# A change to a kernel

A Trainium2 kernel in raw Bass. Each change is traced through the code before it is run; then its result is given, and at the end why.

## The inputs

From the reference program:

~~~python
D_MODEL = 1024
BATCH = 1
SEQ = 256
DEPTH = 1
POOL_WINDOWS = (2, 4, 8, 16)
POOL_GROUPS = len(POOL_WINDOWS)
POOL_GROUP_DIM = D_MODEL // 8
POOL_WIDTH = POOL_GROUPS * POOL_GROUP_DIM
DN_HEAD_DIM = 128
DN_HEADS = D_MODEL // 128
DN_WIDTH = DN_HEADS * DN_HEAD_DIM
CONV_WIDTH = 4
CHUNK = 64
FFN_HIDDEN = ((8 * D_MODEL // 3) + 127) // 128 * 128
N_SUBLAYERS = 3
RMS_EPS = 1e-6
L2_EPS = 1e-6
MIX_IN_SIZES = (POOL_WIDTH, DN_WIDTH, DN_WIDTH, DN_WIDTH, DN_WIDTH, DN_HEADS, DN_HEADS, D_MODEL, D_MODEL)
MIX_IN_WIDTH = int(sum(MIX_IN_SIZES))
MIX_IN_SPLITS = tuple(int(s) for s in np.cumsum(MIX_IN_SIZES)[:-1])
DEPTH_2 = 2
N_ATTN_HEADS = 8
ATTN_HEAD_DIM = 64
ATTN_WIDTH = N_ATTN_HEADS * ATTN_HEAD_DIM
MOBA_BLOCK = 256
MOBA_TOPK = 3
Q_CHUNK = 16
CONV_WIDTH_2 = 512
CONV_K = 3
N_BRANCH = 2
SPLIT_SIZES = (ATTN_WIDTH, ATTN_WIDTH, ATTN_WIDTH, CONV_WIDTH_2, CONV_WIDTH_2, CONV_WIDTH_2, D_MODEL, D_MODEL)
IN_COLS = sum(SPLIT_SIZES)
PEER_HEADS = 8
def setup_inputs(seed=0):
    out = dict(first_inputs(seed))
    for name, value in second_inputs(seed + 1).items():
        if name != "x":
            out[name + "_2"] = value
    return out
def setup_inputs(seed=0):
    import zlib
    import numpy as np
    out = dict(_drawn_inputs(seed))
    spreads = {}
    factors = {'ada_b': 2.9, 'dn_norm_g': 3.818, 'norm2_g_2': 2.827, 'final_g_2': 2.902}
    for name, (base, spread) in spreads.items():
        noise = np.random.default_rng([zlib.crc32(name.encode()), seed]).standard_normal(out[name].shape)
        drawn = base * np.exp(spread * noise) if base else spread * noise
        out[name] = __import__('jax').numpy.asarray(drawn.astype(out[name].dtype))
    for name, factor in factors.items():
        out[name] = (out[name] * factor).astype(out[name].dtype)
    return out
~~~

## The kernel

This version passes the check below. Parts that the changes do not touch are left out, as marked.

~~~python
from contextlib import ExitStack
import numpy as np
import concourse.bass as bass
from concourse import mybir
ALU = mybir.AluOpType
ACT = mybir.ActivationFunctionType
F32 = mybir.dt.float32
F32R = mybir.dt.float32r
BF16 = mybir.dt.bfloat16
U32 = mybir.dt.uint32
AX = mybir.AxisListType.X
P = 128
T = 256
TT = T // P
D = 1024
DT = D // P
# ... lines 17 to 19 left out
NPOOL = len(POOL_WINDOWS)
PADP = 16
# ... lines 22 to 26 left out
LAYERS = 2
# ... lines 28 to 35 left out
UNIT = 1024
# ... lines 37 to 47 left out
U_L2 = U_FFN2 + N_FFN
O_QK, O_V, O_REST, O_AP, O_CP, O_OUT, O_WQ, O_SK, O_PEER = 0, 8, 12, 40, 44, 48, 56, 72, 74
N_L2 = O_PEER + 2 * NKEYS
N_UNITS = U_L2 + LAYERS * N_L2
# ... lines 52 to 58 stand in the diff
def _layout():
    at = 0
    for name, n in (("c", 8), ("c2", 8), ("ada_b", N_ADA1), ("b_ada2", LAYERS * N_ADA2), ("norm_g", 24),
                    ("final_g", 8), ("conv_w", CONV * 24), ("pool_scale", 4), ("dn_g", 1), ("a_log", 8),
# ... lines 63 to 66 left out
N_PAR = _layout()
# ... lines 68 to 77 left out
def _layout2():
    at = 0
    for name, n in (("upto", 128), ("future", 128), ("levels", LEVELS * 128), ("inv_count", NPOOL * T),
# ... lines 81 to 84 left out
N_K2 = _layout2()
N_SMALLW = 8 * 16 + NPOOL * 128
ARENA = T * NKEYS
K2_AT = ARENA - N_K2 - N_SMALLW
EXTRA = 3328
def build(nc, weights, ada_weights, params, const1, const2, smallw, out):
    with ExitStack() as ctx:
        def sb(name, shape, dt=F32):
            return ctx.enter_context(nc.sbuf_tensor(name, shape, dt))
        sems = {}
        def sem(name):
            if name not in sems:
                sems[name] = ctx.enter_context(nc.semaphore(name))
            return sems[name]
        ring = sb("ring", [P, RING, UNIT])
        x_t = sb("x_t", [P, DT, T])
        w_hi = sb("w_hi", [P, 2, UNIT], F32R)
        w_lo = sb("w_lo", [P, 2, UNIT], F32R)
        h_hi = sb("h_hi", [P, DT, T], F32R)
        h_lo = sb("h_lo", [P, DT, T], F32R)
        act_hi = sb("act_hi", [P, 2, T], F32R)
        act_lo = sb("act_lo", [P, 2, T], F32R)
        arena = sb("arena", [P, ARENA])
        extra = sb("extra", [P, EXTRA])
        par = sb("par", [P, N_PAR])
        k1 = sb("k1", [P, N_K1])
        mod = sb("mod", [P, N_ADA1 + LAYERS * N_ADA2])
        nscale = sb("nscale", [P, 7 * 8])
# ... lines 113 to 115 left out
        acc = ctx.enter_context(nc.psum_tensor("acc", [P, 4, 512], F32))
        st = ctx.enter_context(nc.psum_tensor("st", [P, 4, 512], F32))
        acc_t = acc[:, :, :].rearrange("p b (u t) -> p (b u) t", u=2)
        def pc(name, i=0, n=None):
            at, size = _COLS[name]
            return par[:, at + i:at + i + (size - i if n is None else n)]
# ... lines 122 to 136 left out
        upto, future = k2c("upto"), k2c("future")
# ... lines 138 to 140 left out
        sw_at = K2_AT + N_K2
# ... lines 142 to 146 left out
        ada_ring = ar(ARENA // 2, ADA_RING, UNIT)
# ... lines 148 to 150 left out
        nh = ar(23816, DT, T)
# ... lines 152 to 209 left out
        experts = arena[:, :].rearrange("p (n t) -> p n t", t=T)
        half1 = ARENA // 2
        qq = ar(0, 16, T)
        scores = ar(half1, 32, NKEYS)
# ... lines 214 to 232 left out
        ada_landed = [sem(f"ada_landed{s}") for s in range(ADA_RING)]
        ada_taken = sem("ada_taken")
        ada_piece = sem("ada_piece")
        ada_diag = sem("ada_diag")
# ... lines 237 to 239 left out
        def landed_count(u, i=None, per=0):
            assert per % RING == 0
            n = 16 * (u // RING + 1)
            return n if i is None else i * (16 * (per // RING)) + n
        def plus(i, per, n):
            return n if i is None else i * per + n
        stage_done = sem("stage_done")
        def stage(eng, n):
            eng.drain().then_inc(stage_done, 1)
            eng.wait_ge(stage_done, 4 * n)
# ... lines 250 to 257 left out
        ST = {}
# ... lines 259 to 264 left out
        def quarter(banks, r):
            return banks[:, r // 2, (r % 2) * T:(r % 2) * T + T]
        def shift1(s):
            return mod[:, 24 * s:24 * s + 8]
        def scale1(s):
            return mod[:, 24 * s + 8:24 * s + 16]
        def gate1(s):
            return mod[:, 24 * s + 16:24 * s + 24]
        def mod2(l, k):
            at = N_ADA1 + N_ADA2 * l + 8 * k
            return mod[:, at:at + 8]
# ... lines 276 to 281 stand in the diff
                for s in range(RING):
                    sp.wait_ge(taken, i * RING + (s + 1 - RING))
                    sp.dma_start(ring[:, s, :],
                                 weights[bass.ds(i * RING + s, 1), :, :].rearrange("a p n -> p (a n)"))\
                      .then_inc(landed[s], 16)
        @block.scalar
        def _(eng):
# ... lines 289 to 296 stand in the diff
                    eng.wait_ge(used, plus(i, per, nth(u - 2)))
                nc_a.activation(w_hi[:, u % 2, :], ring[:, u % RING, :], ACT.Copy).then_inc(hi_ready, 1)
            def step(u, i=None, per=0):
                if u + 2 < N_UNITS:
                    hi(u + 2, i, per)
                else:
                    eng.wait_ge(used, nth(u))
            def steps(u, n):
                for k in range(n):
                    step(u + k)
            def split(name, before, src, n):
                for half in range(2):
                    t = slice(half * n // 2, (half + 1) * n // 2)
                    eng.wait_ge(sem(name + "_full"), before + half + 1)
                    nc_a.activation(h_hi[:, t, :], src[:, t, :], ACT.Copy).then_inc(sem(name + "_hi"), 1)
            def norm(n, m=None):
                eng.wait_ge(sem("sumsq"), n + 1)
                nc_a.activation(std, st[:, 3, 0:T], ACT.Sqrt, scale=1.0 / D, bias=kc("eps")).then_inc(sem("std"), 1)
                if m is not None:
                    split("norm", 2 * m, nh, DT)
            eng.wait_ge(sem("par_in"), 16)
            eng.wait_ge(sem("k1_in"), 16)
            nc_a.activation(sc[:, :], pc("c"), ACT.Silu).then_inc(sem("silu_c"), 1)
            hi(U_FFN1)
# ... lines 321 to 326 stand in the diff
                    nc_a.activation(gate_s[:, b, :], st[:, b, 0:T], ACT.Silu).then_inc(sem("silu_gate"), 1)
                def upper(j, i=None):
                    eng.wait_ge(sem("act"), plus(i, 4, FT * f + j + 1))
                    nc_a.activation(act_hi[:, j % 2, :], act[:, j % 2, :], ACT.Copy).then_inc(sem("act_hi"), 1)
                def body(j, i=None, per=0):
                    silu((j + 1) % 2)
                    step(base + 3 + 3 * j, i, per)
                    upper(j + 1, i)
                    step(base + 4 + 3 * j, i, per)
                    step(base + 5 + 3 * j, i, per)
                step(base)
                silu(0)
                step(base + 1)
                upper(0)
                step(base + 2)
# ... lines 342 to 347 left out
            norm(1, 1)
            for p in range(14):
                steps(U_MIX + 2 * p, 2)
                src = st[:, p % 4, :].rearrange("p (u t) -> p u t", u=2)
                if p < 2:
                    dst = xp[:, 2 * p:2 * p + 2, PADP:PADP + T]
                else:
                    dst = qkv_raw[:, 2 * (p - 2):2 * (p - 1), 3:3 + T]
                nc_a.activation(dst, src, ACT.Copy).then_inc(sem("proj_out"), 1)
# ... lines 357 to 361 left out
            for p in range(14, 26):
                steps(U_MIX + 2 * p, 2)
# ... lines 364 to 369 left out
                dst = (z_s, g_pool, g_dn)[m // 4][:, 2 * (m % 4):2 * (m % 4) + 2, :]
                src = st[:, p % 4, :].rearrange("p (u t) -> p u t", u=2)
                nc_a.activation(dst, src, ACT.Silu if m < 4 else ACT.Sigmoid).then_inc(sem("proj_out"), 1)
            eng.wait_ge(sem("ba_psum"), 1)
            ba_ps = acc[:, 0, 0:32].rearrange("p (c n) -> p c n", n=16)
# ... lines 375 to 385 left out
            steps(U_POOLP, 4)
# ... lines 387 to 399 left out
            for q in range(6):
                eng.wait_ge(sem("tok_t"), q + 1)
                for j in range(4):
                    n = 4 * q + j
                    src = acc[:, q % 4, j * 128:(j + 1) * 128]
# ... lines 405 to 416 left out
            def out_of(dst, src, name):
                nc_a.activation(dst, src.rearrange("p (a b) -> p a b", b=128), ACT.Copy).then_inc(sem(name), 1)
# ... lines 419 to 421 left out
            for g in range(2):
                eng.wait_ge(sem("s1_psum"), g + 1)
                out_of(s1[:, 4 * g:4 * g + 4, :], acc[:, 2 + g, :], "s1")
            for g in range(2):
                eng.wait_ge(sem("vn1_psum"), g + 1)
                out_of(v_new[:, 8 + 4 * g:12 + 4 * g, :], acc[:, g, :], "vn1")
# ... lines 428 to 437 left out
            steps(U_DNP, 8)
            split("merged", 0, merged, 8)
            steps(U_MIXO, 8)
# ... lines 441 to 443 left out
            norm(3)
            stage(eng, ST["final1"])
            for l in range(LAYERS):
                U = U_L2 + N_L2 * l
                norm(4 + 2 * l, 3 + 2 * l)
                for p in range(20):
                    steps(U + O_QK + 2 * p, 2)
                    src = st[:, p % 4, :].rearrange("p (u t) -> p u t", u=2)
                    if p < 4:
                        dst = qk2[:, 2 * p:2 * p + 2, :]
                    elif p < 6:
                        dst = vt[:, 2 * p - 8:2 * p - 6, :]
                    elif p < 12:
                        dst = bch[:, 2 * p - 12:2 * p - 10, :]
                    else:
                        dst = (ga2, gc2)[(p - 12) // 4][:, 2 * ((p - 12) % 4):2 * ((p - 12) % 4) + 2, :]
                    nc_a.activation(dst, src, ACT.Copy if p < 12 else ACT.Sigmoid).then_inc(sem("proj2"), 1)
                stage(eng, ST[f"proj{l}"])
                eng.wait_ge(sem("v_tok"), l + 1)
                nc_a.activation(v2, acc[:, 0:2, :], ACT.Copy).then_inc(sem("v2"), 1)
                for h in range(AH):
# ... lines 465 to 472 left out
                    nc_a.activation(pt_b[b], acc[:, b, 0:384], ACT.Copy).then_inc(sem("pt"), 1)
                for m in range(2):
                    eng.wait_ge(sem("pv"), 8 * l + 4 * m + 4)
                    nc_a.activation(h_hi[:, 2 * m:2 * m + 2, :], acc[:, 2 + m, :].rearrange("p (u t) -> p u t", u=2),
# ... lines 477 to 480 left out
                steps(U + O_AP, 8)
                split("mrg2", 2 * l, mrg2, 8)
                steps(U + O_OUT, 8)
                stage(eng, ST[f"out{l}"])
                norm(5 + 2 * l, 4 + 2 * l)
                for p in range(8):
                    steps(U + O_WQ + 2 * p, 2)
                    nc_a.activation(qq[:, 2 * p:2 * p + 2, :], st[:, p % 4, :].rearrange("p (u t) -> p u t", u=2),
                                    ACT.Copy).then_inc(sem("qq"), 1)
                for u in range(2):
                    for t in range(TT):
                        for half in range(2):
                            if (t, half) == (1, 1):
                                step(U + O_SK + u)
                            else:
                                eng.wait_ge(sem("sk"), 6 * l + 3 * u + 2 * t + half + 1)
                            nc_a.activation(scores[:, 16 * t + 8 * u + 4 * half:16 * t + 8 * u + 4 * half + 4, :],
                                            acc[:, 2 * t + half, :].rearrange("p (a b) -> p a b", b=128), ACT.Copy)\
                                .then_inc(sem("scores"), 1)
                stage(eng, ST[f"wq{l}"])
                base = U + O_PEER
                n_key = NKEYS * l
                def gelu_of(n, i=None):
                    dst = experts[:, n, :] if i is None else \
                        experts[:, bass.ds(i * 4 + n, 1), :].rearrange("p a t -> p (a t)")
                    nc_a.activation(dst, st[:, n % 2, 0:T], ACT.Gelu_apprx_tanh).then_inc(sem("gelu"), 1)
                def u_half(first):
                    step(base + first)
                    with eng.Fori(0, HALF // 4 - 1) as i:
                        for k in range(4):
                            gelu_of(first + k, i)
                            step(base + first + k + 1, i, 4)
                    for n in range(first + HALF - 4, first + HALF):
                        gelu_of(n)
                        if n + 1 < first + HALF:
                            step(base + n + 1)
# ... lines 517 to 525 left out
                def upper(n, i=None):
                    src = experts[:, n, :] if i is None else \
                        experts[:, bass.ds(i * 4 + n, 1), :].rearrange("p a t -> p (a t)")
                    nc_a.activation(act_hi[:, n % 2, :], src, ACT.Copy).then_inc(sem("gated_hi"), 1)
                def v_half(first):
                    v_base = base + NKEYS
                    upper(first)
                    upper(first + 1)
                    with eng.Fori(0, HALF // 4 - 1) as i:
                        for k in range(4):
                            eng.wait_ge(used, plus(i, 4, nth(v_base + first + k)))
                            upper(first + k + 2, i)
                            step(v_base + first + k, i, 4)
                    for n in range(first + HALF - 4, first + HALF):
                        if n + 2 < first + HALF:
                            eng.wait_ge(used, nth(v_base + n))
                            upper(n + 2)
                        step(v_base + n)
# ... lines 544 to 547 left out
            norm(8)
        @block.vector
        def _(eng):
# ... lines 551 to 553 left out
            def lo(u, i=None, per=0):
                eng.wait_ge(hi_ready, plus(i, per, nth(u)))
                v.tensor_tensor(w_lo[:, u % 2, :], ring[:, u % RING, :], w_hi[:, u % 2, :], ALU.subtract)\
                    .then_inc(taken, 1)
            def step(u, i=None, per=0):
                if u + 2 < N_UNITS:
                    lo(u + 2, i, per)
                else:
                    eng.wait_ge(used, nth(u))
            def steps(u, n):
                for k in range(n):
                    step(u + k)
            def split(name, before, src, n, at=0):
                for half in range(2):
                    t = slice(half * n // 2, (half + 1) * n // 2)
                    eng.wait_ge(sem(name + "_hi"), before + half + 1)
                    v.tensor_tensor(h_lo[:, t, :], src[:, t, :], h_hi[:, t, :], ALU.subtract)\
                        .then_inc(sem(name + "_lo"), 1)
            def norm(n, a, b, dst, m=None):
                v.tensor_tensor(nh, x_t[:, :, :], x_t[:, :, :], ALU.mult).then_inc(sem("sq"), 1)
                eng.wait_ge(sem("std"), n + 1)
                link(v.reciprocal(rstd, std))
                for t in range(DT):
                    ins = v.scalar_tensor_tensor(out=dst[:, t, :], in0=x_t[:, t, :], scalar=a[:, t:t + 1], in1=rstd,
                                                 op0=ALU.mult, op1=ALU.mult)
                if b is None:
                    ins.then_inc(sem("normed"), 1)
                    return
                link(ins)
                for t in range(DT):
                    ins = v.tensor_scalar(dst[:, t, :], dst[:, t, :], b[:, t:t + 1], None, ALU.add)
                    if t % 4 == 3:
                        ins.then_inc(sem("norm_full"), 1)
                split("norm", 2 * m, nh, DT)
            def mac(q, k, sums, i=None):
                n = 8 * q + k
                vec = sc if q < N_ADA1 // 8 else pc("c2")
                w = ada_ring[:, n % ADA_RING, :]
                eng.wait_ge(ada_landed[n % ADA_RING], plus(i, 16 * (8 // ADA_RING), 16 * (n // ADA_RING + 1)))
                if k == 0:
                    ins = v.tensor_scalar(sums, w, vec[:, k:k + 1], None, ALU.mult)
                else:
                    eng.wait_ge(ada_taken, plus(i, 8, n))
# ... lines 597 to 616 stand in the diff
                                            in1=pc("norm_g", 8 * s, 8), op0=ALU.add, op1=ALU.mult))
            def scale2_of(l, k):
                at = 24 + 16 * l + 8 * k
                link(v.scalar_tensor_tensor(out=nscale[:, at:at + 8], in0=mod2(l, 3 * k + 1), scalar=1.0,
                                            in1=pc(("n1g2", "n2g2")[k], 8 * l, 8), op0=ALU.add, op1=ALU.mult))
            eng.wait_ge(sem("par_in"), 16)
            eng.wait_ge(sem("silu_c"), 1)
            eng.wait_ge(sem("k1_in"), 16)
            for q in range(Q_FFN[0]):
                for k in range(8):
                    mac(q, k, part[:, q % 2, :])
                    if k == 3 and q > 0:
                        take_block(q - 1, st[:, 2 * ((q - 1) % 2):, :])
            lo(U_FFN1)
            lo(U_FFN1 + 1)
            take_block(Q_FFN[0] - 1, st[:, 2 * ((Q_FFN[0] - 1) % 2):, :])
            add_bias(0, Q_FFN[0])
            scale1_of(0)
            eng.wait_ge(sem("x_in"), 16)
            stage(eng, ST["ada"])
            def add_to_x(gate):
                for t in range(DT):
                    ins = v.scalar_tensor_tensor(out=x_t[:, t, :], in0=acc_t[:, t, :], scalar=gate[:, t:t + 1],
                                                 in1=x_t[:, t, :], op0=ALU.mult, op1=ALU.add)
                link(ins)
            def ffn(f):
                norm((0, 2)[f], nscale[:, 16 * f:16 * f + 8], shift1(2 * f), nh, (0, 2)[f])
                base = (U_FFN1, U_FFN2)[f]
                def mult(j, i=None):
                    eng.wait_ge(sem("silu_gate"), plus(i, 4, FT * f + j + 1))
                    b = j % 2
                    v.tensor_tensor(act[:, b, :], gate_s[:, b, :], st[:, 2 + b, 0:T], ALU.mult).then_inc(sem("act"), 1)
                def lower(j, i=None):
                    eng.wait_ge(sem("act_hi"), plus(i, 4, FT * f + j + 1))
                    b = j % 2
                    v.tensor_tensor(act_lo[:, b, :], act[:, b, :], act_hi[:, b, :], ALU.subtract)\
                        .then_inc(sem("act_lo"), 1)
                q0 = Q_FFN[f]
                def body(j, i=None, per=0):
                    t, k = max(j - 1, 0) // 4, (j - 1) % 4
                    sums = part_ffn[:, t, :] if i is None else \
                        part_ffn[:, bass.ds(i * 1 + t, 1), :].rearrange("p a n -> p (a n)")
                    step(base + 2 + 3 * j, i, per)
                    if j > 0:
# ... lines 661 to 672 stand in the diff
                lower(0)
                for j in range(5):
                    body(j)
                with eng.Fori(0, (FT - 6) // 4) as i:
                    for j in range(4):
                        body(5 + j, i, 12)
                take_block(q0 + 4, st[:, 2:4, :])
                add_bias(q0, q0 + 5)
                link(v.tensor_scalar(half_gate[:, 8 * f:8 * f + 8], gate1(2 * f), 0.5, None, ALU.mult))
                step(base + N_FFN - 1)
# ... lines 683 to 687 left out
            norm(1, nscale[:, 8:16], shift1(1), nh, 1)
# ... lines 689 to 703 left out
            for p in range(26):
                steps(U_MIX + 2 * p, 2)
# ... lines 706 to 708 left out
            ba_ps = acc[:, 0, 0:32].rearrange("p (c n) -> p c n", n=16)
# ... lines 710 to 724 left out
            steps(U_POOLP, 4)
# ... lines 726 to 732 left out
            for m in range(8):
                eng.wait_ge(sem("rn_b"), m + 1)
                v.tensor_tensor(qkv[:, 2 * m:2 * m + 2, :], qkv[:, 2 * m:2 * m + 2, :],
                                acc[:, m % 4, :].rearrange("p (u t) -> p u t", u=2), ALU.mult)\
# ... lines 737 to 787 left out
            for m in range(4):
                eng.wait_ge(sem("rno_b"), m + 1)
                o2 = o_t[:, 2 * m:2 * m + 2, :]
                link(v.scalar_tensor_tensor(out=o2, in0=o2, scalar=pc("dn_g"),
                                            in1=acc[:, m, :].rearrange("p (u t) -> p u t", u=2),
# ... lines 793 to 798 left out
            steps(U_DNP, 8)
# ... lines 800 to 805 left out
            steps(U_MIXO, 8)
# ... lines 807 to 810 left out
            norm(3, pc("final_g"), None, x_t)
            scale2_of(0, 0)
            stage(eng, ST["final1"])
            for l in range(LAYERS):
                U = U_L2 + N_L2 * l
                norm(4 + 2 * l, nscale[:, 24 + 16 * l:32 + 16 * l], mod2(l, 0), nh, 3 + 2 * l)
                for k in range(40):
                    step(U + O_QK + k)
                    if l == 0:
                        mac(Q_PROJ + k // 8, k % 8, part[:, (Q_PROJ + k // 8) % 2, :])
                        if k % 8 == 2 and k > 8:
                            q = Q_PROJ + k // 8 - 1
                            take_block(q, acc[:, 2 * (q % 2):, :])
# ... lines 824 to 851 left out
                for m in range(2):
                    eng.wait_ge(sem("y_hi"), 2 * l + m + 1)
                    v.tensor_tensor(h_lo[:, 2 * m:2 * m + 2, :], acc[:, 2 + m, :].rearrange("p (u t) -> p u t", u=2),
                                    h_hi[:, 2 * m:2 * m + 2, :], ALU.subtract)
# ... lines 856 to 870 stand in the diff
                v.tensor_tensor(gc2, acc_t, gc2, ALU.mult).then_inc(sem("acc_free"), 1)
                eng.wait_ge(sem("acc_free"), 2 * l + 2)
                for half in range(2):
                    t = slice(4 * half, 4 * half + 4)
                    v.tensor_tensor(mrg2[:, t, :], mrg2[:, t, :], gc2[:, t, :], ALU.add).then_inc(sem("mrg2_full"), 1)
                split("mrg2", 2 * l, mrg2, 8)
# ... lines 877 to 891 stand in the diff
                def pace(n):
                    paced["work"] += n
                    while paced["units"] < HALF and paced["work"] >= PACE * (paced["units"] + 1):
                        step(base + paced["units"])
                        paced["units"] += 1
                def top16(src, vals, places, n, width):
                    for half in range(2):
                        at = slice(8 * half, 8 * half + 8)
                        for k in range(n):
                            ins = v.max(vals[:, k, at], src[:, k, :])
                            pace(width)
                        link(ins)
                        for k in range(n):
                            ins = v.max_index(places[:, k, at], vals[:, k, at], src[:, k, :])
                            pace(width)
                        link(ins)
                        if half == 0:
                            for k in range(n):
                                ins = v.match_replace(src[:, k, :], vals[:, k, at], src[:, k, :], -3.4028234e38)
# ... lines 911 to 958 left out
                def build(half, g, i=None):
                    n = 2 * TURNS * l + TURNS * half + g
                    if g > 0:
                        eng.wait_ge(sem("g_psum"), plus(i, 2, n))
                    at = slice(GROUP * g, GROUP * g + GROUP) if i is None else                         bass.ds(i * (2 * GROUP) + GROUP * g, GROUP)
                    for k, dst, numbers in ((1, hot_r, kc("iota")[:, HALF * half:HALF * half + HALF]),
                                            (0, hot_l, kc("iota"))):
                        width = NKEYS if k == 0 else HALF
                        v.tensor_tensor(dst, selt[:, k, at].unsqueeze(2).to_broadcast([P, GROUP, width]),
                                        numbers.unsqueeze(1).to_broadcast([P, GROUP, width]), ALU.is_equal)                            .then_inc(sem("hot_l" if k == 0 else "hot_eq"), 1)
                def multiply(half, g, i=None):
                    n = 2 * TURNS * l + TURNS * half + g
                    eng.wait_ge(sem("g_psum"), plus(i, 2, n + 1))
                    at = slice(GROUP * g, GROUP * g + GROUP) if i is None else                         bass.ds(i * (2 * GROUP) + GROUP * g, GROUP)
# ... lines 973 to 975 left out
                def lower(n, i=None):
                    eng.wait_ge(sem("gated_hi"), plus(i, 4, NKEYS * l + n + 1))
                    src = experts[:, n, :] if i is None else                         experts[:, bass.ds(i * 4 + n, 1), :].rearrange("p a t -> p (a t)")
                    v.tensor_tensor(act_lo[:, n % 2, :], src, act_hi[:, n % 2, :], ALU.subtract)                        .then_inc(sem("gated_lo"), 1)
# ... lines 980 to 986 left out
                def u_turn(half, g, i=None):
                    u = base + HALF + 2 * g
                    step(u, i, 4)
                    build(half, g, i)
                    step(u + 1, i, 4)
                    if g > 0:
                        multiply(half, g - 1, i)
                def v_turn(half, g, i=None):
                    u = base + NKEYS + 2 * g
                    if g < TURNS - 1:
                        lower(2 * g + 2, i)
                    step(u, i, 4)
                    build(half, g, i)
                    if g < TURNS - 1:
                        lower(2 * g + 3, i)
                    step(u + 1, i, 4)
# ... lines 1003 to 1007 left out
                lower(0)
                lower(1)
# ... lines 1010 to 1012 left out
                lower(HALF)
                lower(HALF + 1)
                with eng.Fori(0, HALF // 4 - 1) as i:
                    for k in range(4):
                        lower(HALF + k + 2, i)
                        step(v_base + HALF + k, i, 4)
                for n in range(NKEYS - 4, NKEYS):
                    if n + 2 < NKEYS:
                        lower(n + 2)
                    step(v_base + n)
                add_to_x(mod2(l, 5))
                stage(eng, ST[f"peer_d{l}"])
            norm(8, pc("final_g2"), None, nh)
        @block.gpsimd
# ... lines 1027 to 1050 stand in the diff
            for buf in (xp, pool_a, pool_b):
                ins = g.memset(buf[:, :, 0:PADP], 0.0)
            link(ins)
            eng.wait_ge(sem("proj_out"), 2)
            src = xp
            for k in range(NPOOL):
                dst = (pool_a, pool_b)[k % 2]
                w = 1 << k
                link(g.tensor_tensor(dst[:, k:NPOOL, PADP:PADP + T], src[:, k:NPOOL, PADP:PADP + T],
                                     src[:, k:NPOOL, PADP - w:PADP + T - w], ALU.add))
                src = dst
            eng.wait_ge(sem("k2_in"), 16)
# ... lines 1063 to 1073 left out
                    eng.wait_ge(sem("lv_x"), 4 * (lv - 1))
                g.tensor_tensor(off_t[lv % 2], a_t, level_mask[:, lv, :].unsqueeze(1).to_broadcast([P, 16, P]),
                                ALU.mult).then_inc(sem("lv_off"), 1)
            for name in ("mix_solve", "mix_state", "mix_o", "mix_out"):
# ... lines 1078 to 1094 stand in the diff
                    t, s = r // 2, r % 2
                    eng.wait_ge(sem("place"), 4 * l + r + 1)
                    hv = hot[:, s, :].rearrange("p (g k a) -> p g k a", k=TOPK, a=TOPK)
                    g.tensor_tensor(hv, hv, tif5[:, 8 * t:8 * t + 8, s, :].unsqueeze(2)
                                    .to_broadcast([P, 8, TOPK, TOPK]), ALU.mult).then_inc(sem("place_key"), 1)
                stage(eng, ST[f"peer_a{l}"])
                def weigh(half, n, i=None):
                    eng.wait_ge(sem("hot_eq"), plus(i, 1, 2 * TURNS * l + TURNS * half + n + 1))
                    at = slice(GROUP * n, GROUP * n + GROUP) if i is None else bass.ds(i * GROUP + GROUP * n, GROUP)
# ... lines 1104 to 1111 left out
            eng.dma_start(out, nh.rearrange("p a t -> p (a t)")).then_inc(sem("out"), 16)
            eng.wait_ge(sem("out"), 16)
        @block.tensor
        def _(eng):
            mm = nc.tensor.matmul
            def product(u, dst, hi_t, lo_t, i=None, per=0, first=False, last=False, shared=False):
                eng.wait_ge(hi_ready, plus(i, per, nth(u)))
                for t in range(DT):
                    w = w_hi[:, u % 2, t * P:(t + 1) * P]
                    start = first and (t == 0 if shared else t % 2 == 0)
                    mm(dst(t), w, hi_t(t), start=start, stop=False, skip_group_check=True)
                    mm(dst(t), w, lo_t(t), start=False, stop=False, skip_group_check=True)
                eng.wait_ge(taken, plus(i, per, u + 1))
                for t in range(DT):
                    ins = mm(dst(t), w_lo[:, u % 2, t * P:(t + 1) * P], hi_t(t), start=False,
                             stop=last and (t == DT - 1 or not shared), skip_group_check=True)
                ins.then_inc(used, 1)
            def norm(m=None):
                n = norm_count[0]
                norm_count[0] += 1
                eng.wait_ge(sem("sq"), n + 1)
                for t in range(DT):
                    ins = mm(st[:, 3, 0:T], ones, nh[:, t, :], start=t == 0, stop=t == DT - 1)
                ins.then_inc(sem("sumsq"), 1)
                if m is not None:
                    eng.wait_ge(sem("norm_lo"), 2 * m + 2)
            norm_count = [0]
            def piece(q, r, dst, sums, i=None):
                eng.wait_ge(ada_taken, plus(i, 8, 8 * q + 8))
                mm(dst, ones, sums, start=True, stop=True, skip_group_check=True).then_inc(ada_piece, 1)
            def total(q, banks, reused=True):
                if reused:
                    eng.wait_ge(ada_diag, 4 * (q - 1))
                for r in range(4):
                    piece(q, r, quarter(banks, r), part[:, q % 2, r * T:(r + 1) * T])
            eng.wait_ge(sem("k1_in"), 16)
            for q in range(Q_FFN[0]):
                total(q, st[:, 2 * (q % 2):, :], reused=q >= 2)
            eng.wait_ge(sem("zrow"), 1)
            stage(eng, ST["ada"])
            def clear_acc():
                for b in range(4):
                    mm(acc[:, b, :], zrow[0:1, :], zrow[0:1, :].unsqueeze(1).to_broadcast([1, 4, P]), start=True, stop=False,
                       skip_group_check=True)
            def accumulate(u, b, i=None, per=0, last=False):
                product(u, lambda t: acc_t[:, t, :], lambda t: act_hi[:, b, :], lambda t: act_lo[:, b, :],
                        i, per, last=last)
            def tile(dst, u, i=None, per=0):
                product(u, lambda t: dst, lambda t: h_hi[:, t, :], lambda t: h_lo[:, t, :], i, per,
                        first=True, last=True, shared=True)
            def ffn(f):
# ... lines 1163 to 1168 left out
                q0 = Q_FFN[f]
                def body(j, i=None, per=0):
                    if j > 4:
                        t, r = (j - 1) // 4 - 1, (j - 1) % 4
                        sums = part_ffn[:, t, r * T:(r + 1) * T] if i is None else \
# ... lines 1174 to 1176 left out
                    eng.wait_ge(sem("act_lo"), plus(i, 4, FT * f + j + 1))
# ... lines 1178 to 1190 left out
            def pairs(base, n, sem_name, before, behind=None):
                for p in range(n):
                    if p >= 4:
                        eng.wait_ge(sem(sem_name), before + p - 3)
                    for k in range(2):
                        tile(st[:, p % 4, k * T:(k + 1) * T], base + 2 * p + k)
                        if behind is not None:
                            behind(2 * p + k)
            norm(1)
            pairs(U_MIX, 26, "proj_out", 0)
            eng.wait_ge(sem("sw_in"), 16)
# ... lines 1202 to 1207 left out
            def kmajor(base, n, at=0, waits=None, behind=None):
                for k in range(n):
                    if waits is not None:
# ... lines 1211 to 1223 left out
            eng.wait_ge(sem("k2_in"), 16)
# ... lines 1225 to 1254 left out
            for q in range(6):
                if q >= 4:
                    eng.wait_ge(sem("tok_out"), q - 3)
                for j in range(4):
                    n = 4 * q + j
                    src = qkv[:, 16 + n % 8, (n // 8) * P:(n // 8 + 1) * P] if n < 16 else qkv[:, 8 + n - 16, 0:P]
# ... lines 1261 to 1316 left out
            for m in range(4):
                for k in range(2):
                    ins = mm(acc[:, m, k * T:(k + 1) * T], select[0:8, 2 * m + k, :], rn[0:8, :],
# ... lines 1320 to 1327 left out
            norm()
            stage(eng, ST["final1"])
            for l in range(LAYERS):
                U = U_L2 + N_L2 * l
                norm(3 + 2 * l)
                def behind_proj(k):
                    if l == 0 and k % 8 == 1 and k > 8:
                        q = Q_PROJ + k // 8 - 1
                        total(q, acc[:, 2 * (q % 2):, :])
                pairs(U + O_QK, 20, "proj2", 20 * l, behind_proj)
# ... lines 1338 to 1346 left out
                def values_of(h):
# ... lines 1348 to 1351 left out
                    nc.tensor.transpose(acc[:, b, 0:128], p_b[b][:, 0, 0:128], ident)
                    nc.tensor.transpose(acc[:, b, 128:256], p_b[b][:, 1, 0:128], ident)
                    nc.tensor.transpose(acc[:, b, 256:384], p_b[b][:, 1, 128:256], ident)\
# ... lines 1355 to 1357 left out
                    o = acc[64 * b:64 * b + 64, 2 + m // 2, (m % 2) * T:(m % 2) * T + T]
# ... lines 1359 to 1362 left out
                for t in range(TT):
                    for n in range(4):
                        ins = nc.tensor.transpose(acc[:, t, n * P:(n + 1) * P], vt[:, n, t * P:(t + 1) * P], ident)
                ins.then_inc(sem("v_tok"), 1)
                scores_of(0)
                eng.wait_ge(sem("v2"), l + 1)
                for h in range(AH):
                    if h + 1 < AH:
# ... lines 1371 to 1391 stand in the diff
                    eng.wait_ge(taken, n_u + 1)
                    for t in range(TT):
                        for half in range(2):
                            if u == 1:
                                eng.wait_ge(sem("scores"), 8 * l + 2 * t + half + 1)
                            for k in range(4):
                                n = 4 * half + k
                                for part_ in (w_hi, w_lo):
                                    w = part_[:, n_u % 2, n * P:(n + 1) * P].bitcast(F32)
                                    ins = mm(acc[:, 2 * t + half, k * P:(k + 1) * P],
# ... lines 1402 to 1407 stand in the diff
                def u_tile(n, i=None):
                    if n_key + n >= 2:
                        eng.wait_ge(sem("gelu"), plus(i, 4, n_key + n - 1))
                    tile(st[:, n % 2, 0:T], base + n, i, 4)
# ... lines 1412 to 1424 left out
                def token_gates(half, g, i=None):
                    n = 2 * TURNS * l + TURNS * half + g
                    eng.wait_ge(sem("hot_l"), plus(i, 2, n + 1))
                    eng.wait_ge(sem("hot_r"), plus(i, 2, n + 1))
                    if n >= 2:
                        eng.wait_ge(sem("g_mult"), plus(i, 2, n - 1))
# ... lines 1431 to 1446 left out
                def v_unit(n, i=None):
                    eng.wait_ge(sem("gated_lo"), plus(i, 4, n_key + n + 1))
                    accumulate(base + NKEYS + n, n % 2, i, 4, last=n == NKEYS - 1)
# ... lines 1450 to 1460 left out
            norm()
# ... lines 1462 to 1494 left out
def _weights(a):
# ... lines 1496 to 1498 left out
    for base, w_in, w_out in ((U_FFN1, "ffn1_w_in", "ffn1_w_out"), (U_FFN2, "ffn2_w_in", "ffn2_w_out")):
# ... lines 1500 to 1516 left out
    for l in range(LAYERS):
        U = U_L2 + l * N_L2
# ... lines 1519 to 1530 left out
        base = U + O_PEER
# ... lines 1532 to 1534 left out
def kernel(**inputs):
# ... lines 1536 to 1538 left out
    weights, smallw = _weights(a)
# ... lines 1540 to 1547 left out
    params = np.concatenate([cols[n] for n in _COLS] + [x], 1)
# ... lines 1549 to 1558 left out
~~~

## The check

Each version is built for the chip and then run in the instruction-level simulator with its race detector on. The run must end, and the outputs must be finite and agree with the reference within bounds. A version can fail by a data race, a semaphore race, a deadlock, NaN or inf, wrong values, a read of memory that it has not written, or a refusal by the build. The simulator fills memory that was never written with NaN and refuses most reads of bytes that still belong to an earlier tile.

## Change 1, to the kernel above

~~~diff
--- before.py
+++ after.py
@@ -52,7 +52,7 @@
 ADA_RING = 4
 N_BLOCKS = (N_ADA1 + LAYERS * N_ADA2) // 8
 Q_FFN = (3, 8)
-OUT_TAKES = {1: 17, 7: 18, 12: 19}
+OUT_TAKES = {1: 17, 12: 18, 23: 19}
 Q_PROJ, Q_OUT = 13, 18
 assert N_UNITS % RING == 0
 _COLS = {}
@@ -276,6 +276,10 @@
         block = ctx.enter_context(nc.Block())
         @block.sync
         def _(sp):
+            sp.dma_start(par[:, :], params[:, 0:N_PAR]).then_inc(sem("par_in"), 16)
+            sp.wait_ge(ada_landed[1], 16)
+            sp.dma_start(x_t[:, :, :].rearrange("p a t -> p (a t)"), params[:, N_PAR:N_PAR + DT * T])\
+              .then_inc(sem("x_in"), 16)
             for s in range(RING):
                 sp.dma_start(ring[:, s, :], weights[s]).then_inc(landed[s], 16)
             with sp.Fori(1, N_UNITS // RING) as i:
@@ -289,8 +293,6 @@
             link = linker(eng, "act_chain")
             nc_a = nc.scalar
             eng.dma_start(k1[:, :], const1).then_inc(sem("k1_in"), 16)
-            eng.dma_start(arena[:, K2_AT:K2_AT + N_K2], const2).then_inc(sem("k2_in"), 16)
-            eng.dma_start(arena[:, sw_at:sw_at + N_SMALLW], smallw).then_inc(sem("sw_in"), 16)
             def hi(u, i=None, per=0):
                 eng.wait_ge(landed[u % RING], landed_count(u, i, per))
                 if u >= U_FFN1 + 2:
@@ -321,6 +323,9 @@
             hi(U_FFN1 + 1)
             stage(eng, ST["ada"])
             def ffn(f):
+                if f == 0:
+                    eng.dma_start(arena[:, K2_AT:K2_AT + N_K2], const2).then_inc(sem("k2_in"), 16)
+                    eng.dma_start(arena[:, sw_at:sw_at + N_SMALLW], smallw).then_inc(sem("sw_in"), 16)
                 norm((0, 2)[f], (0, 2)[f])
                 base = (U_FFN1, U_FFN2)[f]
                 def silu(b):
@@ -597,20 +602,24 @@
                     ins = v.scalar_tensor_tensor(out=sums, in0=w, scalar=vec[:, k:k + 1], in1=sums,
                                                  op0=ALU.mult, op1=ALU.add)
                 ins.then_inc(ada_taken, 1)
-            def take(q, r, src, i=None, upto=None):
+            def take(q, r, src, i=None, upto=None, between=None):
+                n = 4 * q + r
                 eng.wait_ge(ada_piece, plus(i, 4, 4 * q + (r if upto is None else upto) + 1))
+                if n > 0:
+                    eng.wait_ge(sem("ada_mod"), plus(i, 4, n))
                 v.tensor_tensor(diag, src.rearrange("p (u n) -> p u n", n=P),
                                 ident.unsqueeze(1).to_broadcast([P, 2, P]), ALU.mult).then_inc(ada_diag, 1)
-                eng.wait_ge(ada_diag, plus(i, 4, 4 * q + r + 1))
-                dst = mod[:, 8 * q + 2 * r:8 * q + 2 * r + 2] if i is None else \
-                    mod[:, bass.ds(i * 8 + (8 * q + 2 * r), 2)]
+                if between is not None:
+                    between()
+                eng.wait_ge(ada_diag, plus(i, 4, n + 1))
+                dst = mod[:, 2 * n:2 * n + 2] if i is None else mod[:, bass.ds(i * 8 + 2 * n, 2)]
                 v.tensor_reduce(dst, diag, AX, ALU.add).then_inc(sem("ada_mod"), 1)
-                eng.wait_ge(sem("ada_mod"), plus(i, 4, 4 * q + r + 1))
             def take_block(q, banks):
                 for r in range(4):
                     take(q, r, quarter(banks, r), upto=r | 1)
             def add_bias(first, last):
                 cols = slice(8 * first, 8 * last)
+                eng.wait_ge(sem("ada_mod"), 4 * last)
                 link(v.tensor_tensor(mod[:, cols], mod[:, cols], pc("ada_b", 8 * first, 8 * (last - first)), ALU.add))
             def scale1_of(s):
                 link(v.scalar_tensor_tensor(out=nscale[:, 8 * s:8 * s + 8], in0=scale1(s), scalar=1.0,
@@ -661,12 +670,15 @@
                         mac(q0 + t, 2 * k, sums, i)
                     step(base + 3 + 3 * j, i, per)
                     mult(j + 1, i)
-                    lower(j + 1, i)
+                    def rest():
+                        if j > 0:
+                            mac(q0 + t, 2 * k + 1, sums, i)
+                        lower(j + 1, i)
+                        step(base + 4 + 3 * j, i, per)
                     if j > 4:
-                        take(q0 + t - 1, k, st[:, 2 + (j + 1) % 2, T:2 * T], i)
-                    step(base + 4 + 3 * j, i, per)
-                    if j > 0:
-                        mac(q0 + t, 2 * k + 1, sums, i)
+                        take(q0 + t - 1, k, st[:, 2 + (j + 1) % 2, T:2 * T], i, between=rest)
+                    else:
+                        rest()
                 step(base)
                 step(base + 1)
                 mult(0)
@@ -856,15 +868,15 @@
                 eng.wait_ge(sem("yc_hi"), l + 1)
                 v.tensor_tensor(h_lo[:, 4:8, :], yc, h_hi[:, 4:8, :], ALU.subtract)
                 stage(eng, ST[f"attn{l}"])
-                def out_steps(first, n):
+                def out_steps(first, n, banks=st):
                     for k in range(first, first + n):
                         step(U + O_AP + k)
                         if l == 0:
-                            for m in range(3 * k // 2, 3 * (k + 1) // 2):
+                            for m in range(3 * k // 4, 3 * (k + 1) // 4):
                                 mac(Q_OUT + m // 8, m % 8, part[:, (Q_OUT + m // 8) % 2, :])
                             if k in OUT_TAKES:
                                 q = OUT_TAKES[k]
-                                take_block(q, st[:, 2 * (q % 2):, :])
+                                take_block(q, banks[:, 2 * (q % 2):, :])
                 out_steps(0, 4)
                 v.tensor_tensor(mrg2, acc_t, ga2, ALU.mult).then_inc(sem("acc_free"), 1)
                 out_steps(4, 4)
@@ -877,15 +889,18 @@
                 out_steps(8, 8)
                 add_to_x(mod2(l, 2))
                 if l == 0:
+                    add_bias(Q_PROJ, Q_OUT)
+                    scale2_of(0, 1)
+                stage(eng, ST[f"out{l}"])
+                norm(5 + 2 * l, nscale[:, 32 + 16 * l:40 + 16 * l], mod2(l, 3), nh, 4 + 2 * l)
+                out_steps(16, 16, acc)
+                steps(U + O_SK, 2)
+                if l == 0:
                     q = N_BLOCKS - 1
                     take_block(q, st[:, 2 * (q % 2):, :])
-                    add_bias(Q_PROJ, N_BLOCKS)
-                    scale2_of(0, 1)
+                    add_bias(Q_OUT, N_BLOCKS)
                     scale2_of(1, 0)
                     scale2_of(1, 1)
-                stage(eng, ST[f"out{l}"])
-                norm(5 + 2 * l, nscale[:, 32 + 16 * l:40 + 16 * l], mod2(l, 3), nh, 4 + 2 * l)
-                steps(U + O_WQ, 18)
                 stage(eng, ST[f"wq{l}"])
                 base = U + O_PEER
                 paced = {"work": 0, "units": 0}
@@ -1027,24 +1042,20 @@
         def _(eng):
             link = linker(eng, "pool_chain")
             g = nc.gpsimd
-            eng.dma_start(par[:, :], params[:, 0:N_PAR]).then_inc(sem("par_in"), 16)
-            eng.dma_start(x_t[:, :, :].rearrange("p a t -> p (a t)"), params[:, N_PAR:N_PAR + DT * T])\
-               .then_inc(sem("x_in"), 16)
             def ada_loads(first, last):
-                def load(n, i=None):
-                    if i is not None:
-                        eng.wait_ge(ada_taken, i * ADA_RING + (n - ADA_RING + 1))
-                    src = ada_weights[n] if i is None else \
-                        ada_weights[bass.ds(i * ADA_RING + n, 1), :, :].rearrange("a p n -> p (a n)")
+                def load(n, i):
+                    eng.wait_ge(ada_taken, i * ADA_RING + (n - ADA_RING + 1))
+                    src = ada_weights[bass.ds(i * ADA_RING + n, 1), :, :].rearrange("a p n -> p (a n)")
                     eng.dma_start(ada_ring[:, n % ADA_RING, :], src).then_inc(ada_landed[n % ADA_RING], 16)
-                if first == 0:
-                    for n in range(ADA_RING):
-                        load(n)
-                    first = ADA_RING
                 with eng.Fori(0, (last - first) // ADA_RING) as i:
                     for k in range(ADA_RING):
                         load(first + k, i)
-            ada_loads(0, 8 * Q_FFN[0])
+            def first_loads(first):
+                for n in range(first, first + ADA_RING):
+                    eng.dma_start(ada_ring[:, n % ADA_RING, :], ada_weights[n])\
+                       .then_inc(ada_landed[n % ADA_RING], 16)
+            first_loads(0)
+            ada_loads(ADA_RING, 8 * Q_FFN[0])
             stage(eng, ST["ada"])
             ada_loads(8 * Q_FFN[0], 8 * Q_FFN[1])
             stage(eng, ST["ffn0"])
@@ -1078,17 +1089,22 @@
                 stage(eng, ST[name])
             ada_loads(8 * Q_FFN[1], 8 * Q_PROJ)
             stage(eng, ST["ffn1"])
+            first_loads(8 * Q_PROJ)
             stage(eng, ST["final1"])
             for l in range(LAYERS):
                 if l == 0:
-                    ada_loads(8 * Q_PROJ, 8 * Q_OUT)
+                    ada_loads(8 * Q_PROJ + ADA_RING, 8 * Q_OUT)
                 stage(eng, ST[f"proj{l}"])
                 link(g.memset(zc[:, :, 0:2], 0.0))
                 g.tensor_tensor(zc[:, :, 2:2 + T], bch[:, 4:8, :], bch[:, 8:12, :], ALU.mult).then_inc(sem("zc"), 1)
+                if l == 0:
+                    first_loads(8 * Q_OUT)
                 stage(eng, ST[f"attn{l}"])
                 if l == 0:
-                    ada_loads(8 * Q_OUT, 8 * N_BLOCKS)
+                    ada_loads(8 * Q_OUT + ADA_RING, 8 * Q_OUT + 3 * 16 // 4)
                 stage(eng, ST[f"out{l}"])
+                if l == 0:
+                    ada_loads(8 * Q_OUT + 3 * 16 // 4, 8 * N_BLOCKS)
                 stage(eng, ST[f"wq{l}"])
                 tif5 = tif.rearrange("p (g s) k -> p g s k", s=2)
                 for r in range(4):
@@ -1371,21 +1387,18 @@
                         scores_of(h + 1)
                     values_of(h)
                 stage(eng, ST[f"attn{l}"])
-                def behind_out(k):
+                def behind_out(k, banks=st):
                     if l == 0 and k + 1 in OUT_TAKES:
                         q = OUT_TAKES[k + 1]
-                        total(q, st[:, 2 * (q % 2):, :])
+                        total(q, banks[:, 2 * (q % 2):, :])
                 kmajor(U + O_AP, 4, behind=behind_out)
                 eng.wait_ge(sem("acc_free"), 2 * l + 1)
                 kmajor(U + O_CP, 4, at=4, behind=lambda k: behind_out(4 + k))
                 kmajor(U + O_OUT, 8, waits=lambda k: (sem("mrg2_lo"), 2 * l + k // 4 + 1),
                        behind=lambda k: behind_out(8 + k))
-                if l == 0:
-                    q = N_BLOCKS - 1
-                    total(q, st[:, 2 * (q % 2):, :])
                 stage(eng, ST[f"out{l}"])
                 norm(4 + 2 * l)
-                pairs(U + O_WQ, 8, "qq", 8 * l)
+                pairs(U + O_WQ, 8, "qq", 8 * l, lambda k: behind_out(16 + k, acc))
                 eng.wait_ge(sem("qq"), 8 * l + 8)
                 for u in range(2):
                     n_u = U + O_SK + u
@@ -1402,6 +1415,9 @@
                                              qq[:, 8 * u + n, t * P:(t + 1) * P], w,
                                              start=part_ is w_hi, stop=part_ is w_lo)
                             ins.then_inc(used if (t, half) == (1, 1) else sem("sk"), 1)
+                if l == 0:
+                    q = N_BLOCKS - 1
+                    total(q, st[:, 2 * (q % 2):, :])
                 stage(eng, ST[f"wq{l}"])
                 base = U + O_PEER
                 n_key = NKEYS * l
~~~

### Trace

1. The diff by hunk.
   - `OUT_TAKES` becomes {1: 17, 12: 18, 23: 19}.
   - The `par` and `x_t` loads move to the sync queue, with a wait on `ada_landed[1]`.
   - The `const2` and `smallw` loads move on the scalar queue to after stage "ada".
   - `take` gains `between`, a leading `ada_mod` wait, and loses its trailing one. `add_bias` gains a wait of 4*last.
   - The vector ffn `body` puts the second `mac`, `lower` and `step` between the two halves of `take`.
   - `out_steps` runs 32 units at 3/4 mac per unit, the last 16 behind O_WQ with banks of `acc`. Block 20 is taken after O_SK, and the biases are split at Q_OUT.
   - gpsimd gets `first_loads`, earlier prefetches, and `ada_loads` running on past stage out0.
   - The tensor queue has `behind_out` in the O_WQ pairs, and total(20) after the SK products.

2. Sync loads. Does `sp.wait_ge(ada_landed[1], 16)` hang? Its increment comes from `first_loads(0)`, which issues DMAs with no wait before them. The vector queue waits for `par_in` and `x_in`, and scalar waits for `par_in`. The first ring loads start later but depend on nothing from the vector queue. This closes. The `const2` load now follows stage "ada", and the printed readers on gpsimd and tensor wait `k2_in` themselves. Its range starts at K2_AT, and whether anything else lives there in ffn is decided by lines left out.

3. `take` numbering. FT = 2816/128 = 22, so the loop makes (22-6)//4 = 4 trips after j = 0..4. For j = 5: t = 1, k = 0, q = q0, n = 4*q0. With f = 0, n = 12, and blocks 0..2 left `ada_mod` at 12. A middle trip i = 2, j = 7 waits 8+14 = 22, the 22 earlier takes. The last trip i = 3, j = 8 waits 12+15 = 27. `diag` is therefore overwritten only after the prior reduction. `add_bias` waits 4*last, which restores the read-after-write order for `mod`.

4. Does `between` make a cycle? The take's piece is the one at the head of tensor `body(j)`, before the printed wait on `act_lo` j+1, a count `lower(j)` has already met in the previous body. The piece needs block q0+t-1, whose eight macs ended in earlier bodies. Lines 1174 to 1176 are partly left out, but nothing printed asks for `lower(j+1)` or the reduction. The macs keep the order 2k, 2k+1, so the `ada_taken` counts match. No cycle appears.

5. Mac schedule over k = 0..31. `range(3*k//4, 3*(k+1)//4)` gives k=0: none; k=1: m=0; k=10: m=7; k=21: m=15; k=30: m=22; k=31: m=23. Block 18 ends at k=10, with total at k=11 and take at k=12. Block 19 ends at k=21, with total at 22 and take at 23. `part[1]` is reused by block 19 at k=11, long after take(17) at k=1; `part[0]` by block 20 at k=22, after take(18) at k=12. All 24 macs are covered.

6. Load schedule. `first_loads(144)` covers n = 144..147; the next call covers 148..155 in two trips; the rest is 156..167 in three trips. Through k=15 macs up to m=11 (n=155) run, so stage out0 is reached. Load 155 waits `ada_taken` 152, met at k=10. There is no deadlock. Whether `first_loads(144)` overlaps attention buffers in the arena is left out.

7. PSUM. total(19) writes acc banks 2 and 3; `add_to_x` read them before stage out0. Its take at k=23 precedes `lo` of unit O_SK on the vector queue, and the SK products wait on `taken` for that. total(20) uses st banks 0 and 1 after `qq` reached 8, so scalar has finished reading them. These close.

8. The arena in the O_WQ phase. `ada_ring = ar(ARENA // 2, ADA_RING, UNIT)`, with ARENA = 256*128 = 32768, covers columns 16384..20479: slot s starts at 16384+1024s. `scores = ar(half1, 32, NKEYS)`, with half1 = 16384, covers 32*128 = 4096 columns, again 16384..20479. They are the same bytes. Before the change all ring use ended before stage out0. Now macs 12..23 run in the phase in which scalar writes `scores`. Does anything order the last macs before those writes?

9. The writes by address. For u=0, t=1 scalar writes entries 16..23, columns 18432..19455: slot 2. For u=1, t=1 it writes entries 24..31, columns 19456..20479: slot 3. Mac m=22 is n=166, slot 2. Mac m=23 is n=167, slot 3.

10. The order for slot 2. At k=30 vector does `step(U+O_AP+30)`, unit O_WQ+14, which runs `lo(U+O_SK)` and increments `taken`; only then comes mac 22, reading `ada_ring` slot 2. Tensor's u=0 products wait `qq` and `eng.wait_ge(taken, n_u + 1)`, which that `lo` satisfies. Scalar waits only on `sk` and then writes `scores`. Scalar's own `hi` waits concern `used` and `landed`, and the ring reload behind `landed` waits for older `taken` values. None includes mac 22.

11. The order for slot 3. At k=31 `lo(U+O_SK+1)` increments `taken`, then mac 23 reads slot 3. Tensor's u=1 products need exactly that `taken` count and `scores` counts from scalar. Scalar then writes slot 3 after `sk`. Mac 23 increments only `ada_taken`, which total(20) waits for, but total(20) stands after all SK products. Neither scalar nor the SK products wait for it. The vector stage wq0 barrier is later than both.

12. Could queue speed close this? The mac is probably finished by the time the SK products and the copy are done, so the values may well be right. The Trainium skill's overview says engines run in parallel and synchronize only through semaphores, so likelihood is no ordering. The read by the vector engine and the write by the scalar engine stay unordered on the same SBUF bytes.

13. Remaining places. `add_bias(13, 18)` waits 72, met by take(17). `scale2_of(0, 1)` needs mod block 13, biased there. Layer 1 scales need blocks 16 and 19, biased before use. Numerically the design holds.

14. Weighing. Counts, PSUM banks and block order hold, and no cycle is visible. The unordered pair in steps 10 and 11 comes from program structure, not from a rare schedule, so a race detector should report macs 22 and 23 against the `scores` copies. The forecast is a data race on the arena bytes shared by `ada_ring` and `scores`; hidden attention aliases could only add an earlier race.

Verdict before the run: it fails with a data race (chance of passing: 10 in 100).

### Result

The version failed with a data race.

~~~text
RaceCondition: Single-core race (core 0)
WRITE(arena) without proper synchronization with prior op READ(arena) which is DVE instruction #1175, but this WRITE is only synchronized with DVE instructions through #1174.
Prior Instruction I-4333 : DVE TensorScalarPtr wait:S[ada_taken]>=166 out=[dt.float32@arena_set+20480:[[32768, 128], [1, 1024]]] in=[dt.float32@arena_set+18432:[[32768, 128], [1, 1024]], dt.float32@par_set+14:[[397, 128], [1, 1]], dt.float32@arena_set+20480:[[32768, 128], [1, 1024]]] op0=AluOpType.mult reverse0=False op1=AluOpType.add reverse1=False apply_transpose=False is_tensor_scalar_addr=False is_scalar_tensor_tensor=True is_tensor_tensor_scan=False negate_second_output=False  update:S[ada_taken]++1
Current Instruction I-1155 : ACT Activation wait:S[sk]>=3 out=[dt.float32@arena_set+18432:[[32768, 128], [1, 512]]] in=[dt.float32@acc_set+1024:[[2048, 128], [1, 512]], 0, 1, 0] func=ActivationFunctionType.Copy  update:S[scores]++1
~~~

## Why change 1 failed

Another version passed the same check. Against the failing version:

~~~diff
--- before.py
+++ after.py
@@ -492,6 +492,8 @@
                     steps(U + O_WQ + 2 * p, 2)
                     nc_a.activation(qq[:, 2 * p:2 * p + 2, :], st[:, p % 4, :].rearrange("p (u t) -> p u t", u=2),
                                     ACT.Copy).then_inc(sem("qq"), 1)
+                if l == 0:
+                    eng.wait_ge(ada_taken, 8 * N_BLOCKS)
                 for u in range(2):
                     for t in range(TT):
                         for half in range(2):
~~~

The memory is shared by design: `ada_ring = ar(ARENA // 2, ADA_RING, UNIT)` and `scores = ar(half1, 32, NKEYS)` both start at arena column 16384 and cover 4096 columns. The change spreads the 24 macs over 32 units through `out_steps(16, 16, acc)`, so macs 12 to 23 fall after stage out0.

At k=30 the vector queue first runs `step(U + O_AP + k)`, whose `lo` of unit O_SK increments `taken`. Only then does it run mac m=22 (n=166), which reads slot 2 at 18432. That is I-4333, with `S[ada_taken]>=166`.

The `taken` increment lets the u=0 products run. Scalar waits `sk` >= 3 and copies to entry 16, column 16384 + 2048 = 18432. That is I-1155. Nothing on its path waits for the mac, so the message finds it ordered only through DVE #1174, while the read is #1175. Mac 23 and slot 3 have the same gap with u=1 (likely; not named).

The repair puts `eng.wait_ge(ada_taken, 8 * N_BLOCKS)`, 168, before the score copies, so every mac has completed. That cures the order. In the older kernel all 24 macs ended before the out0 barrier.

The ordering rule comes from the message and from the Trainium skill's architecture overview: engines run in parallel and synchronize only through semaphores. A chip is exposed too: an early copy would replace weights still being read. Harm there is not run.

The trace in hindsight. The forecast was right. Steps 8 to 10 decided it: same columns 16384..20479, mac 22 in slot 2, and its place after the `lo` that frees the SK products. The message confirms 18432, 166 and `sk` >= 3. The named pair settles step 12's doubt about whether likely timing could count as order. Step 14 expected macs 22 and 23; the message names only 22, so 23 stays likely. Step 2 (other users of the `const2` range) and step 6 (`first_loads(144)` against attention buffers) rested on left-out lines. The passing version keeps both placements and raised no report. Step 4 also leaned on partly hidden lines, and the pass shows no deadlock there.

To carry over. When work on one engine is moved past a stage barrier, list every buffer that overlaps its operands in memory and find, for each later writer on another engine, a wait, directly or through another engine's wait, on a semaphore incremented by the last moved read or by a compute instruction or a drain after it on its engine. An increment just before that read does not cover it.
